# A change to a kernel

A Trainium2 kernel in raw Bass. Each change is traced through the code before it is run; then its result is given, and at the end why.

## The inputs

From the reference program:

~~~python
D_MODEL = 1024
BATCH = 1
SEQ = 256
DEPTH = 1
CHUNK = 64
Q_BLOCK = 128
SB_HEADS = 8
SB_HEAD_DIM = 64
DA_HEADS = 4
DA_HEAD_DIM = 64
SB_WIDTH = SB_HEADS * SB_HEAD_DIM
DA_WIDTH = DA_HEADS * 2 * DA_HEAD_DIM
IN_WIDTH = 3 * SB_WIDTH + 3 * DA_WIDTH
N_BRANCH = 2
ROPE_THETA = 500000.0
ROPE_DIM = DA_HEAD_DIM // 4
D_FF = ((8 * D_MODEL // 3 + 255) // 256) * 256
EPS = 1e-6
NEG_INF = -1e30
DEPTH_2 = 2
N_A = DEPTH_2 // 2
N_B = DEPTH_2 - N_A
RMS_EPS = 1e-6
FOX_HEADS = 16
FOX_HEAD_DIM = D_MODEL // FOX_HEADS
FOX_WIDTH = FOX_HEADS * FOX_HEAD_DIM
MLA_HEADS = 16
MLA_NOPE = 64
MLA_ROPE = 32
MLA_V = 64
KV_RANK = 4 * MLA_V
Q_RANK = 12 * MLA_V
ROPE_THETA_2 = 10000.0
D_FF_2 = ((8 * D_MODEL // 3 + 255) // 256) * 256
_drawn_inputs = setup_inputs
def setup_inputs(seed=0):
    out = dict(first_inputs(seed))
    for name, value in second_inputs(seed + 1).items():
        if name != "x":
            out[name + "_2"] = value
    return out
def setup_inputs(seed=0):
    import zlib
    import numpy as np
    out = dict(_drawn_inputs(seed))
    spreads = {}
    factors = {'g_q': 4.433,
     'g_k': 5.702,
     'lam_q1': 8.0,
     'lam_k2': 2.751,
     'g_sub': 4.644,
     'b_gate': 8.0,
     'g_ffn': 3.568,
     'attn_norm_2': 6.24,
     'ffn_norm_2': 3.477,
     'kv_norm_2': 8.0,
     'ckv_norm_2': 8.0,
     'cq_norm_2': 8.0,
     'final_norm_2': 2.785}
    for name, (base, spread) in spreads.items():
        noise = np.random.default_rng([zlib.crc32(name.encode()), seed]).standard_normal(out[name].shape)
        drawn = base * np.exp(spread * noise) if base else spread * noise
        out[name] = __import__('jax').numpy.asarray(drawn.astype(out[name].dtype))
    for name, factor in factors.items():
        out[name] = (out[name] * factor).astype(out[name].dtype)
    return out
~~~

## The kernel

This version passes the check below. Parts that the changes do not touch are left out, as marked.

~~~python
from contextlib import ExitStack
import numpy as np
import concourse.bass as bass
from concourse import mybir
P = 128
TOK = 256
D = 1024
NC = D // P
DFF = ((8 * D // 3 + 255) // 256) * 256
NG = DFF // 256
SLAB = 1024
SLOTS = 6
# ... lines 13 to 15 left out
HEADS = 16
# ... lines 17 to 19 left out
SB, DA, GATE, BRANCH, WOUT, FFN1 = 0, 12, 24, 40, 48, 56
FOX = FFN1 + 6 * NG
# ... lines 22 to 28 left out
GAP = UV + 2
# ... lines 30 to 44 left out
C_ID = 0
# ... lines 46 to 49 left out
C_NEG = 640
C_TRIF = 768
C_MCHUNK = 1024
C_MCAUSAL = 1408
C_COS = 1792
C_SIN = 2048
C_COLS = 2304
# ... lines 57 to 63 stand in the diff
MLA_LAST = 14
def trunk(nc, xT_d, slab_d, vec_d, con_d, pos_d, out_d):
    f32, f32r, i32 = mybir.dt.float32, mybir.dt.float32r, mybir.dt.int32
    ALU, ACT = mybir.AluOpType, mybir.ActivationFunctionType
    with ExitStack() as ctx:
        def sb(name, shape, dt=f32):
            return ctx.enter_context(nc.sbuf_tensor(name, shape, dt))
        def sem(name):
            return ctx.enter_context(nc.semaphore(name))
        stage = sb("stage", [P, SLOTS, SLAB])
        w_hi = sb("w_hi", [P, SLOTS, SLAB], f32r)
        w_lo = sb("w_lo", [P, SLOTS, SLAB], f32r)
        xT = sb("xT", [P, NC, TOK])
        a_pair = sb("a_pair", [P, NC, 2 * TOK], f32r)
        a_hi, a_lo = a_pair[:, :, 0:TOK], a_pair[:, :, TOK:2 * TOK]
        arena = sb("arena", [P, 10240])
        arena_r = sb("arena_r", [P, 8192], f32r)
        vec = sb("vec", [P, V_END])
        con = sb("con", [P, C_END])
        rB = sb("rB", [P, TOK])
        rQ = sb("rQ", [P, TOK])
        rKV = sb("rKV", [P, TOK])
        r_col = sb("r_col", [P, 2])
        sq = sb("sq", [P, 2 * TOK])
        pos = sb("pos", [P, TOK], i32)
        o_raw = sb("o_raw", [P, 2, TOK])
        forget = sb("forget", [P, 96])
        sumsq = sb("sumsq", [P, TOK])
        q_cos = sb("q_cos", [P, TOK])
        q_sin = sb("q_sin", [P, TOK])
        soft_s = sb("soft_s", [P, 2, 384])
        soft_p = sb("soft_p", [P, 2, 384])
        soft_t = sb("soft_t", [P, 2, 384])
        tmp = sb("tmp", [P, 6, TOK])
        small = sb("small", [P, 64])
        bank = [ctx.enter_context(nc.psum_tensor(f"bank{i}", [P, 512], f32)) for i in range(8)]
        def span(t, a, n):
            return t[:, a:a + n]
        def chunks(t, a, n):
            return t[:, a:a + n * TOK].rearrange("p (c t) -> p c t", t=TOK)
        sb_q, sb_k = chunks(arena, 0, 4), chunks(arena, 1024, 4)
        sb_v = span(arena, 2048, 1024).rearrange("p (t n) -> p t n", t=2)
        da_q, da_k = chunks(arena, 3072, 4), chunks(arena, 4096, 4)
        da_v = span(arena, 5120, 1024).rearrange("p (t n) -> p t n", t=2)
        gates = chunks(arena, 6144, 16)
        fox_q, fox_k = chunks(arena, 0, 8), chunks(arena, 2048, 8)
        fox_v = span(arena, 4096, 2048).rearrange("p (t n) -> p t n", t=2)
        mla_q, mla_k = chunks(arena, 0, 16), chunks(arena, 4096, 16)
        mla_v = span(arena, 8192, 2048).rearrange("p (t n) -> p t n", t=2)
        eps_v = span(arena, 8192, TOK)
        k_rope = span(arena, 3840, TOK)
        low = chunks(arena, 9216, 4)
        oa_hi, oa_lo = chunks(arena_r, 0, 4), chunks(arena_r, 1024, 4)
        ob_hi, ob_lo = chunks(arena_r, 2048, 4), chunks(arena_r, 3072, 4)
        ff_hi, ff_lo = chunks(arena_r, 0, 2), chunks(arena_r, 512, 2)
# ... lines 119 to 126 stand in the diff
        mo_hi, mo_lo = b_hi, b_lo
        wf = span(vec, V_WF, 128).rearrange("p (k h) -> p k h", h=HEADS)
        wf_split = sb("wf_split", [P, NC, 32], f32r)
        wf_hi, wf_lo = wf_split[:, :, 0:16], wf_split[:, :, 16:32]
        ident = span(con, C_ID, P)
        ones = span(con, C_ONES, P)
        eps = span(con, C_COLS, 1)
# ... lines 134 to 137 left out
        in_x = [sem(f"in_x{i}") for i in range(4)]
        in_vec, in_con, in_pos, out_done = (sem(n) for n in ("in_vec", "in_con", "in_pos", "out_done"))
        loaded = [sem(f"loaded{i}") for i in range(SLOTS)]
        hi_made, lo_made, slab_done = sem("hi_made"), sem("lo_made"), sem("slab_done")
        x_ready, ahi_ready, alo_ready = sem("x_ready"), sem("ahi_ready"), sem("alo_ready")
        bhi_ready, blo_ready = sem("bhi_ready"), sem("blo_ready")
        sum_done, r_ready, col_done, col_ready = sem("sum_done"), sem("r_ready"), sem("col_done"), sem("col_ready")
        qk_taken, v_taken = sem("qk_taken"), sem("v_taken")
        z_done, z_log, z_masked, incl_done, a_exp, a_masked, sbo_done, sbo_hi, sbo_lo = (
            sem(n) for n in ("z_done", "z_log", "z_masked", "incl_done", "a_exp", "a_masked",
                             "sbo_done", "sbo_hi", "sbo_lo"))
        g_taken, g_scaled, g_ready, branch_taken = (sem(n) for n in ("g_taken", "g_scaled", "g_ready", "branch_taken"))
        pair_sq, pair_sum, pair_r, pair_n, pair_ready = (
            sem(n) for n in ("pair_sq", "pair_sum", "pair_r", "pair_n", "pair_ready"))
        rot_done = [sem(f"rot_done{i}") for i in range(2)]
        lam_ready, lamx_ready, lamc_ready = sem("lam_ready"), sem("lamx_ready"), sem("lamc_ready")
        ds_done, ds_taken, ds_exp, dp_ready, dt_done, dt_taken, do_done, do_taken, dms_done, dr_ready, \
            dn_ready, do_hi, do_lo = (
                sem(n) for n in ("ds_done", "ds_taken", "ds_exp", "dp_ready", "dt_done", "dt_taken", "do_done",
                                 "do_taken", "dms_done", "dr_ready", "dn_ready", "do_hi", "do_lo"))
        mix_ready, mhi_ready, mlo_ready = sem("mix_ready"), sem("mhi_ready"), sem("mlo_ready")
        acc_done = sem("acc_done")
# ... lines 160 to 168 stand in the diff
            sem(n) for n in ("epsv_ready", "latms_ready", "lathi_ready", "latlo_ready", "latsum_done", "latr_ready", "latcol_done",
                             "latcol_ready"))
        uq_rotated, uq_nope, uk_taken, uv_taken, rope_ready, krope_ready = (
            sem(n) for n in ("uq_rotated", "uq_nope", "uk_taken", "uv_taken", "rope_ready",
                             "krope_ready"))
        uq_rope = [sem(f"uq_rope{i}") for i in range(8)]
        fin_made = sem("fin_made")
        trig_arg, trig_ready = sem("trig_arg"), sem("trig_ready")
# ... lines 177 to 183 stand in the diff
        def latent(i):
            if i < 6:
                return span(vec, V_CQ + i, 1), cq_hi[:, i, :], cq_lo[:, i, :]
            return span(vec, V_CKV + i - 6, 1), ckv_hi[:, i - 6, :], ckv_lo[:, i - 6, :]
        def lat_bank(i):
            return half((4, 0, 1, 2)[i % 4], 0)
        def gain(m, c):
            return span(vec, V_GAIN + 8 * m + c, 1)
# ... lines 192 to 200 left out
        def soft_bank(g):
            if g < HEADS:
                return bank[4 if g % 2 else 6]
            k = (g - HEADS) // 2
            if g % 2:
                return bank[3 if 2 * k < MLA_ROWS else 4]
            return bank[6]
# ... lines 208 to 212 left out
        def da_pair(p):
            return span(arena, (3072, 4096)[p % 2] + 2 * TOK * (p // 2), 2 * TOK)
# ... lines 215 to 229 left out
        def uq_packed(t, step):
            heads = 4 if step[0] == "R" else 2
# ... lines 232 to 245 left out
        def _(sp):
            for n in range(SLOTS):
                sp.dma_start(stage[:, n, :], slab_d[n]).then_inc(loaded[n], 16)
                if n == 0:
                    sp.dma_start(vec[:, :], vec_d).then_inc(in_vec, 16)
                    for i in range(4):
                        sp.dma_start(xT[:, 2 * i:2 * i + 2, :], xT_d[:, 2 * i:2 * i + 2, :]).then_inc(in_x[i], 16)
                if n == 4:
                    sp.dma_start(con[:, :], con_d).then_inc(in_con, 16)
                    sp.dma_start(pos[:, :], pos_d).then_inc(in_pos, 16)
            def load(n, at):
                m = n - SLOTS
                sp.wait_ge(lo_made, (uq_slab("B" + UQ_STEP[m][1]) if m in UQ_STEP else m) + 1)
                if n == GAP:
                    sp.dma_start(stage[:, n % SLOTS, 0:8], slab_d[at, :, 0:8]).then_inc(loaded[n % SLOTS], 16)
                else:
                    sp.dma_start(stage[:, n % SLOTS, :], slab_d[at]).then_inc(loaded[n % SLOTS], 16)
            def rotary_rows(g):
                sp.wait_ge(uq_rotated, g + 1)
                if g == 3:
                    sp.wait_ge(krope_ready, 16)
                for j in range(4):
                    for rows, t in zip((slice(64, 96), slice(96, 128)), uq_turned(g)):
                        sp.dma_start(mla_q[rows, 4 * g + j, :], t[32 * j:32 * j + 32, :]
                                     ).then_inc(uq_rope[2 * g + j // 2], 16)
            def ffn_loads(base, first=0):
                for n in range(base, base + 5):
                    load(n, n - first)
                with sp.Fori(0, NG - 1) as i:
                    for c, shift in enumerate((1, 1, -2, 0, 0, 0)):
                        n = base + 5 + c
                        sp.wait_ge(lo_made, i * SLOTS + (n + 1 - SLOTS))
                        sp.dma_start(stage[:, n % SLOTS, :],
# ... lines 279 to 281 left out
            def swap_halves(p):
                sp.wait_ge(pair_n, p + 1)
                if p == 0:
                    sp.wait_ge(swap_clear, 1)
                if p >= 2:
                    sp.wait_ge(pair_ready, p - 1)
                x = da_pair(p).rearrange("p (c t) -> p c t", t=TOK)
# ... lines 289 to 294 stand in the diff
                    swap_halves((6, 8, 11, 12).index(n - GATE))
# ... lines 296 to 301 stand in the diff
            for n in range(FFN2 + 6 * NG, FFN3):
                load(n, n + (0 if n < G0 else 4 if n < UK else -3 if n < GAP else -1))
                if n - UQ in (2, 8, 11, 14):
                    rotary_rows((2, 8, 11, 14).index(n - UQ))
            ffn_loads(FFN3, 1)
            for i, (c, count) in enumerate(OUT_PARTS[:-1]):
                sp.wait_ge(out_ready, i + 1)
                sp.dma_start(out_d[:, c:c + count, :], outT[:, c:c + count, :]).then_inc(out_done, 16)
            sp.wait_ge(out_done, 16 * len(OUT_PARTS))
        @block.tensor
        def _(pe):
            def mm(out, lhsT, rhs, start):
                return nc.tensor.matmul(out, lhsT, rhs, start=start, stop=True, skip_group_check=True)
# ... lines 315 to 323 left out
            def first_column_slabs(n, outs, m):
                pe.wait_ge(lo_made, n + len(outs))
                def product(i, k, low):
                    slot, w = (n + i) % SLOTS, slice(k * P, k * P + P)
# ... lines 328 to 340 left out
                for ins in last:
                    ins.then_inc(slab_done, 1)
            def column_slab(n, slot, out, hi=a_hi, lo=a_lo, kv=False):
# ... lines 344 to 348 left out
                last.then_inc(slab_done, 1)
            def row_slab(n, slot, x_hi, x_lo, first, free={}, order=range(NC), between=None):
# ... lines 351 to 357 left out
                last.then_inc(slab_done, 1)
            def last_rows(n, xs, hi_ready, lo_ready, head=4):
# ... lines 360 to 376 left out
                for c in range(head, NC):
                    for j, slot in enumerate((s0, s1)):
                        last = by_weights(slot, c * P, acc(c), *xs[j], False)
                        if c == NC - 1:
                            last.then_inc(slab_done, 1)
# ... lines 382 to 391 left out
            def qkv_slab(J, c, n, m):
# ... lines 393 to 413 left out
                last.then_inc(slab_done, 1)
# ... lines 415 to 450 left out
            def da_norm_sum(p):
# ... lines 452 to 456 left out
                mm(pair_bank(p)[:, :], con[:, C_PAIR:C_PAIR + P], sq[:, :], True).then_inc(pair_sum, 1)
            def da_scores(h):
# ... lines 459 to 461 left out
                for e in range(2):
                    r = slice(64 * e, 64 * e + 64)
# ... lines 464 to 466 left out
            def turn(probs, b):
                for i in range(3):
                    last = nc.tensor.transpose(b[:, i * P:(i + 1) * P], probs[:, i * P:(i + 1) * P], ident)
# ... lines 470 to 480 left out
                else:
                    pe.wait_ge(sbo_lo, 4)
                values(da_v, h, 128, soft_t[:, h % 2, :], half(5, 0)).then_inc(do_done, 1)
            def da_out_sum(h):
                pe.wait_ge(do_taken, h + 1)
                mm(half(1, 0), ones, sq[:, 0:TOK], True).then_inc(dms_done, 1)
# ... lines 487 to 502 stand in the diff
                if k == 0:
                    pe.wait_ge(uk_taken, 1)
                    pe.wait_ge(krope_ready, 16)
                    pe.wait_ge(latcol_ready, 1)
                    pe.wait_ge(uq_nope, 4)
                if k == 4:
                    pe.wait_ge(uk_taken, 2)
                pe.wait_ge(s_taken, HEADS + 2 * k)
                for g in (2 * k, 2 * k + 1):
                    for out, of_q, of_k in TILES:
                        last = mm(soft_bank(HEADS + g)[:, out], mla_q[:, g, of_q], mla_k[:, g, of_k], out.start == 0)
                    last.then_inc(s_done, 1)
# ... lines 515 to 526 left out
            def attend(n):
# ... lines 528 to 532 left out
                if n - 3 in FOX_AT:
                    outputs(FOX_AT[n - 3])
# ... lines 535 to 555 left out
            def wide_slab(n, slot, out):
# ... lines 557 to 561 left out
                last.then_inc(slab_done, 1)
# ... lines 563 to 631 left out
            for s in range(8):
# ... lines 633 to 647 left out
                last.then_inc(slab_done, 1)
                attend(n)
            rows_out(WOUT, lambda c: (b_hi[:, c, :], b_lo[:, c, :]), lambda c: (mhi_ready, c // 2 + 1),
                     lambda c: (mlo_ready, c // 2 + 1), head=2)
            ffn(0, FFN1)
            for J in range(4, 8):
                for c in range(6):
                    n = FOX + 6 * (J - 4) + c
                    qkv_slab(J, c, n, 2)
                    if n == FOX + 1:
                        pe.wait_ge(wf_ready, 1)
# ... lines 659 to 661 left out
                        last.then_inc(f_raw, 1)
                    if n == FOX + 2:
                        norm_sum(2)
                    if n == FOX + 3:
                        norm_cols(rB, r_ready, 3, bank[7][:, 0:2], col_done)
                    if n == FOX + 4:
                        pe.wait_ge(f_turned, 1)
                        for t in range(2):
                            last = nc.tensor.transpose(bank[7][:, 32 * t:32 * t + 32],
                                                       tmp[0:32, 0, t * P:(t + 1) * P], ident[0:32, 0:32])
# ... lines 672 to 683 stand in the diff
            ffn(1, FFN2)
            for i in range(9):
                n = DQ + i
                if i >= 4:
                    pe.wait_ge(latlo_ready, i - 3)
                if i == 0:
# ... lines 690 to 700 left out
            def keys_slab(e):
# ... lines 702 to 711 left out
                last.then_inc(slab_done, 1)
            def values_slab(e):
# ... lines 714 to 723 left out
                last.then_inc(slab_done, e - 1)
            def uq_step(step):
# ... lines 726 to 740 left out
                last.then_inc(slab_done, 1)
# ... lines 742 to 757 left out
            for c in range(NC):
# ... lines 759 to 766 left out
                else:
# ... lines 768 to 772 left out
                    last.then_inc(slab_done, 1)
# ... lines 774 to 784 left out
        def _(act):
# ... lines 786 to 790 left out
            def split_hi(n, slot, turn):
                act.wait_ge(loaded[slot], 16 * (turn + 1))
                nc.scalar.activation(w_hi[:, slot, :], stage[:, slot, :], ACT.Copy).then_inc(hi_made, 1)
            def next_hi(n):
                m = n + SLOTS
                if m < NSLAB:
                    act.wait_ge(slab_done, n + 1)
# ... lines 798 to 804 left out
                    else:
                        cols = (slice(None), m % SLOTS, slice(0, 8 if m == GAP else SLAB))
                        hi, raw = w_hi[cols], stage[cols]
                    nc.scalar.activation(hi, raw, ACT.Copy).then_inc(hi_made, 1)
# ... lines 809 to 837 left out
            def v_out(J, v, n):
                act.wait_ge(slab_done, n + 1)
                act.wait_ge(col_ready, 1 if J < 4 else 2)
                j = J % 2 if J < 4 else J - 4
                for t in range(2):
                    last = nc.scalar.activation(v[:, t, j * TOK:(j + 1) * TOK], half(V_BANK, t), ACT.Copy,
                                                scale=r_col[:, t:t + 1])
                last.then_inc(v_taken, 1)
            def latent_split(i):
                raw, (g, hi, _) = lat_bank(i), latent(i)
                act.wait_ge(slab_done, DQ + i + 1)
# ... lines 849 to 854 left out
                nc.scalar.activation(hi, raw, ACT.Copy, scale=g).then_inc(lathi_ready, 1)
# ... lines 856 to 861 left out
            def sb_high(c):
                for e in range(2):
# ... lines 864 to 866 left out
                    nc.scalar.activation(sp_hi[:, e, 0:384], soft_p[:, e, :], ACT.Copy).then_inc(sp_high, 1)
# ... lines 868 to 871 left out
            def sb_out(c):
                act.wait_ge(sbo_done, 2 * c + 2)
                nc.scalar.activation(oa_hi[:, c, :], half(5, 0), ACT.Copy).then_inc(sbo_hi, 1)
            def da_exp(h):
                act.wait_ge(ds_taken, h + 1)
                for e in range(2):
                    for t, cols in enumerate((slice(0, 128), slice(128, 384))):
                        i = 2 * e + t
                        last = nc.scalar.activation(soft_p[:, e, cols], soft_s[:, e, cols], ACT.Exp, scale=0.125,
                                                    bias=s_neg[:, i:i + 1], accum_out=s_sum[:, i:i + 1])
                last.then_inc(ds_exp, 1)
            def da_turned(h):
                act.wait_ge(dt_done, h + 1)
                nc.scalar.activation(soft_t[:, h % 2, :], bank[0][:, 0:384], ACT.Copy).then_inc(dt_taken, 1)
# ... lines 886 to 889 left out
            def da_out_norm(h):
# ... lines 891 to 893 left out
                inverse_rms(tmp[:, 4, :], half(1, 0), P).then_inc(dr_ready, 1)
            def da_out(h):
                act.wait_ge(dn_ready, h + 1)
                nc.scalar.activation(ob_hi[:, h, :], tmp[:, 5, :], ACT.Copy).then_inc(do_hi, 1)
            def exps(g):
                act.wait_ge(s_taken, g + 1)
                for t, cols in enumerate((slice(0, 128), slice(128, 384))):
                    i = 2 * (g % 2) + t
                    last = nc.scalar.activation(soft_p[:, g % 2, cols], soft_s[:, g % 2, cols], ACT.Exp,
                                                scale=0.125 if g < HEADS else rq_col[:, t:t + 1],
                                                bias=s_neg[:, i:i + 1], accum_out=s_sum[:, i:i + 1])
                last.then_inc(p_exp, 1)
            def turned(g):
                act.wait_ge(t_done, g + 1)
                nc.scalar.activation(soft_t[:, g % 2, :], bank[7][:, 0:384], ACT.Copy).then_inc(t_taken, 1)
            def out_hi(k):
                act.wait_ge(o_done, 2 * k + 2)
                nc.scalar.activation((fo_hi if k < 8 else mo_hi)[:, k % 8, :], half(5, 0), ACT.Copy).then_inc(o_hi, 1)
# ... lines 912 to 949 left out
            def silu(q, p, scaled, count):
                act.wait_ge(scaled, count)
                nc.scalar.activation(tmp[:, 2 + p, :], tmp[:, p, :], ACT.Silu).then_inc(silu_ready, 1)
            def ff_high(q, p):
                act.wait_ge(ff_made, q + 1)
                nc.scalar.activation(ff_hi[:, p, :], tmp[:, 4 + p, :], ACT.Copy).then_inc(ffhi_ready, 1)
            def low_out(n, i):
                act.wait_ge(slab_done, n + 1)
                nc.scalar.activation(low[:, i, :], half(4 + (0, 2, 1, 3)[i], 1), ACT.Copy).then_inc(low_taken, 1)
            def ffn_first(f, base):
                q = 22 * f
                for c in range(5):
                    n = base + c
                    if c == 1:
                        norm_end(2 * f + 1)
                        nc.scalar.preload_act_table_set("silu_and_others")
                        if f == 0:
                            act.wait_ge(trig_arg, 1)
                            nc.scalar.activation(q_cos[:, :], soft_s[:, 0, 0:TOK], ACT.Sin).then_inc(trig_ready, 1)
                            nc.scalar.activation(q_sin[:, :], soft_s[:, 1, 0:TOK], ACT.Sin).then_inc(trig_ready, 1)
# ... lines 970 to 978 left out
                    act.wait_ge(slab_done, n + 1)
                    split_hi(n + SLOTS, n % SLOTS, n // SLOTS + 1)
            def ffn_round(f, base, i, last=False):
                for c in range(5 if last else 6):
# ... lines 983 to 993 left out
                    if not last or n + SLOTS < NSLAB:
                        act.wait_ge(slab_done, n + 1)
# ... lines 996 to 1009 left out
            for c in range(NC):
                if c % 2 == 0:
                    act.wait_ge(in_x[c // 2], 16)
                nc.scalar.activation(a_hi[:, c, :], xT[:, c, :], ACT.Copy, scale=gain(0, c)).then_inc(ahi_ready, 1)
# ... lines 1014 to 1016 left out
            nc.scalar.activation(wf_hi, wf, ACT.Copy).then_inc(wfhi_ready, 1)
# ... lines 1018 to 1024 left out
            def pair_factor(p):
# ... lines 1026 to 1028 left out
                inverse_rms(tmp[:, 4:6, :].rearrange("p c t -> p (c t)"), pair_bank(p)[:, :], 64).then_inc(pair_r, 1)
# ... lines 1030 to 1032 left out
            for n in range(DA, GATE):
# ... lines 1034 to 1040 left out
                if n == DA:
                    nc.scalar.activation(tri, con[:, C_TRI:C_TRI + 2 * P], ACT.Copy).then_inc(tri_made, 1)
# ... lines 1043 to 1050 left out
            def gates_out(c):
# ... lines 1052 to 1054 left out
                nc.scalar.activation(x, x, ACT.Exp, scale=-1.0).then_inc(g_ready, 2)
# ... lines 1056 to 1068 left out
            for s in range(8):
# ... lines 1070 to 1072 left out
                if side:
                    act.wait_ge(mix_ready, j + 1)
                    nc.scalar.activation(b_hi[:, 2 * j:2 * j + 2, :], gates[:, 2 * j:2 * j + 2, :], ACT.Copy
                                         ).then_inc(mhi_ready, 1)
            rows_out(WOUT)
            after_rows(WOUT, 1)
# ... lines 1079 to 1083 left out
            for n in range(FOX, FOXO):
                if n == FOX + 2:
                    norm_end(2)
                if n == FOX + 5:
                    act.wait_ge(f_abs, 1)
                    log1p_exp(forget[:, 32:64]).then_inc(f_log, 1)
                if (n - FOX) % 6 == 5:
                    v_out(4 + (n - FOX) // 6, fox_v, n)
# ... lines 1092 to 1101 stand in the diff
            ffn(1, FFN2)
            norm_start(4)
            next_hi(after_ffn[1])
            next_hi(after_ffn[1] + 1)
            for i in range(9):
                n = DQ + i
                if i < 4:
                    for c in (2 * i, 2 * i + 1):
                        nc.scalar.activation(b_hi[:, c, :], xT[:, c, :], ACT.Copy, scale=gain(7, c)
# ... lines 1111 to 1121 left out
            def rope_keys():
                act.wait_ge(rope_ready, 2)
                nc.scalar.dma_start(mla_k[64:128, :, :],
                                    k_rope[64:128, :].unsqueeze(1).to_broadcast([64, HEADS, TOK])
                                    ).then_inc(krope_ready, 16)
            def values_out(e):
                act.wait_ge(slab_done, UV + e - 1)
                act.wait_ge(latcol_ready, 1)
                for t in range(2):
                    last = nc.scalar.activation(mla_v[:, t, 512 * (e - 2):512 * (e - 1)],
                                                bank[kv_banks(e)[t]][:, :], ACT.Copy, scale=r_col[:, t:t + 1])
                last.then_inc(uv_taken, 1)
            def uq_nope_out(step):
                pair = 2 * int(step[1]) + (step[0] == "B")
                act.wait_ge(slab_done, uq_slab(step) + 1)
# ... lines 1137 to 1161 left out
            for c in range(NC):
                act.wait_ge(x_ready, 8 * 5 + c + 1)
                nc.scalar.activation(squared[:, c, :], xT[:, c, :], ACT.Square).then_inc(fin_squared, 1)
                for i in {5: (0,), 7: (6, 7)}.get(c, ()):
                    nc.scalar.activation(gained[:, i, :], xT[:, i, :], ACT.Copy, scale=gain(6, i)).then_inc(fin_made, 1)
# ... lines 1167 to 1171 left out
        def _(dve):
# ... lines 1173 to 1181 left out
            def minus_hi(out, a, hi):
                return nc.vector.tensor_tensor(out, a, hi.bitcast(f32), ALU.subtract)
            def split_lo(n, slot):
                dve.wait_ge(hi_made, n + 1)
                minus_hi(w_lo[:, slot, :], stage[:, slot, :], w_hi[:, slot, :]).then_inc(lo_made, 1)
            def next_lo(n):
                m = n + SLOTS - LAG
                if m < NSLAB:
# ... lines 1190 to 1193 left out
                    else:
                        cols = (slice(None), m % SLOTS, slice(0, 8 if m == GAP else SLAB))
                        parts = w_lo[cols], stage[cols], w_hi[cols]
                    minus_hi(*parts).then_inc(lo_made, 1)
            def scaled_lo(out, x, g, hi):
                return nc.vector.scalar_tensor_tensor(out, x, g, hi.bitcast(f32), ALU.mult, ALU.subtract)
            def acc_ready(m, c, last_slab):
                if c < NC - 2:
                    dve.wait_ge(acc_done, 3 * (m - 1) + c // 2 + 1)
                else:
                    dve.wait_ge(slab_done, last_slab + 1)
            def residual(m, c, last_slab):
                acc_ready(m, c, last_slab)
                nc.vector.tensor_tensor(xT[:, c, :], xT[:, c, :], acc(c), ALU.add).then_inc(x_ready, 1)
# ... lines 1208 to 1220 left out
            def qk_out(J, c, n):
                q, k = ((sb_q, sb_k), (da_q, da_k), (fox_q, fox_k), (fox_q, fox_k))[J // 2]
# ... lines 1223 to 1225 left out
                dve.wait_ge(slab_done, n + 1)
# ... lines 1227 to 1232 left out
            def sb_softplus(c):
                for e in range(2):
                    dve.wait_ge(z_log, 2 * c + e + 1)
                    chain(nc.vector.scalar_tensor_tensor(soft_p[:, e, :], bank[6 + e][:, 0:384], 0.0,
                                                         soft_s[:, e, :], ALU.max, ALU.add))
                    own = soft_p[:, e, :].rearrange("p (b t) -> p b t", t=P)[:, 0:3:2, :]
                    below = con[:, C_TRI:C_TRI + P].unsqueeze(1).to_broadcast([P, 2, P])
                    nc.vector.scalar_tensor_tensor(own, below, 1.0, own, ALU.add, ALU.mult).then_inc(z_masked, 1)
                for e in range(2):
                    dve.wait_ge(sp_high, 2 * c + e + 1)
                    minus_hi(sp_lo[:, e, 0:384], soft_p[:, e, :], sp_hi[:, e, 0:384]).then_inc(sp_low, 1)
            def sb_out(c):
                dve.wait_ge(sbo_hi, c + 1)
# ... lines 1246 to 1252 stand in the diff
                dve.wait_ge(ds_done, h + 1)
                if h:
# ... lines 1255 to 1261 stand in the diff
                dve.wait_ge(ds_exp, h + 1)
                chain(nc.vector.reciprocal(s_inv[:, 0:4], s_sum[:, 0:4]))
                nc.vector.tensor_scalar(s_inv[:, 4:6], s_inv[:, 2:4], neg_lam, None, ALU.mult)
                for t, cols in enumerate(TILES):
                    last = nc.vector.tensor_scalar(soft_p[:, 0, cols], soft_p[:, 0, cols], s_inv[:, t:t + 1], None,
                                                   ALU.mult)
                chain(last)
                for t, cols in enumerate(TILES):
                    last = nc.vector.scalar_tensor_tensor(soft_p[:, 0, cols], soft_p[:, 1, cols],
                                                          s_inv[:, 4 + t:5 + t], soft_p[:, 0, cols], ALU.mult,
                                                          ALU.add)
                last.then_inc(dp_ready, 1)
            def da_out(h):
                dve.wait_ge(dr_ready, h + 1)
                if h:
                    dve.wait_ge(do_lo, h)
                nc.vector.scalar_tensor_tensor(tmp[:, 5, :], o_raw[:, h % 2, :], g_sub, tmp[:, 4, :], ALU.mult, ALU.mult
                                               ).then_inc(dn_ready, 1)
            def da_out_low(h):
                dve.wait_ge(do_hi, h + 1)
                minus_hi(ob_lo[:, h, :], tmp[:, 5, :], ob_hi[:, h, :]).then_inc(do_lo, 1)
            def maxima(g):
# ... lines 1284 to 1292 stand in the diff
                                            ).then_inc(s_taken, 1)
                else:
                    times(s_neg[:, i:i + 2], s_max[:, i:i + 2], rq_neg).then_inc(s_taken, 1)
            def probs(g):
                i = 2 * (g % 2)
                dve.wait_ge(p_exp, g + 1)
                chain(nc.vector.reciprocal(s_inv[:, i:i + 2], s_sum[:, i:i + 2]))
                for t, cols in enumerate(TILES):
                    last = nc.vector.tensor_scalar(soft_p[:, g % 2, cols], soft_p[:, g % 2, cols],
                                                   s_inv[:, i + t:i + t + 1], None, ALU.mult)
                last.then_inc(p_ready, 1)
            def out_low(k):
                hi, lo = (fo_hi, fo_lo) if k < 8 else (mo_hi, mo_lo)
                dve.wait_ge(o_hi, k + 1)
                minus_hi(lo[:, k % 8, :], half(5, 0), hi[:, k % 8, :]).then_inc(o_lo, 1)
            def attend_first(n):
# ... lines 1309 to 1311 left out
                if n - 2 in FOX_AT:
                    probs(2 * FOX_AT[n - 2] + 1)
                if n - 1 in FOX_AT:
                    probs(2 * FOX_AT[n - 1])
            def attend(n):
# ... lines 1317 to 1319 left out
                if n - 3 in FOX_AT:
                    out_low(FOX_AT[n - 3])
                if n in FOX_AT:
                    maxima(2 * FOX_AT[n])
                    maxima(2 * FOX_AT[n] + 1)
# ... lines 1325 to 1350 left out
            def gate(q, p, lows):
                both_halves(tmp[:, p, :], 4 + 2 * p, p, lows + 1).then_inc(gu_taken, 1)
                dve.wait_ge(gu_taken, q + 1)
                times(tmp[:, p, :], tmp[:, p, :], rB[:, :]).then_inc(gu_scaled, 1)
            def plain_gate(n, q):
                dve.wait_ge(slab_done, n + 1)
                times(tmp[:, 0, :], half(4, 0), rB[:, :]).then_inc(gu_taken, 1)
            def silu_out(q, p):
                dve.wait_ge(silu_ready, q + 1)
                times(tmp[:, p, :], tmp[:, 2 + p, :], rB[:, :]).then_inc(silu_scaled, 1)
            def up(q, p, lows, ups):
                both_halves(tmp[:, 4 + p, :], 5 + 2 * p, 2 + p, lows + 2).then_inc(up_taken, 1)
                dve.wait_ge(up_taken, ups + 1)
                dve.wait_ge(silu_scaled, q + 1)
                times(tmp[:, 4 + p, :], tmp[:, 4 + p, :], tmp[:, p, :]).then_inc(ff_made, 1)
            def plain_up(n, q, p):
                dve.wait_ge(slab_done, n + 1)
# ... lines 1368 to 1370 left out
            def ff_low(q, p):
                dve.wait_ge(ffhi_ready, q + 1)
                minus_hi(ff_lo[:, p, :], tmp[:, 4 + p, :], ff_hi[:, p, :]).then_inc(fflo_ready, 1)
# ... lines 1374 to 1438 left out
            dve.wait_ge(wfhi_ready, 1)
            minus_hi(wf_lo, wf, wf_hi).then_inc(wf_ready, 1)
            sign, sine = small[:, 6:7], con[:, C_SIN:C_SIN + TOK]
            nc.vector.tensor_tensor_reduce(out=tmp[:, 4, 0:P], in0=con[:, C_ROT:C_ROT + P], in1=con[:, C_NEG:C_NEG + P],
                                           scale=1.0, scalar=0.0, op0=ALU.mult, op1=ALU.add, accum_out=sign
# ... lines 1444 to 1452 left out
            def rotated_pair(p):
# ... lines 1454 to 1459 left out
                nc.vector.tensor_tensor(x, x, r, ALU.add).then_inc(pair_ready, 1)
# ... lines 1461 to 1474 left out
            for c in range(16):
# ... lines 1476 to 1484 left out
                dve.wait_ge(slab_done, n + 1)
# ... lines 1486 to 1494 left out
            for s in range(8):
# ... lines 1496 to 1502 left out
                dve.wait_ge(slab_done, n + 1)
# ... lines 1504 to 1522 left out
            nc.vector.tensor_scalar(cos_arg, cos_arg, 1.5707964, None, ALU.add)
            nc.vector.tensor_scalar(arg, ang, 3.1415925, -3.1415925, ALU.min, ALU.max).then_inc(trig_arg, 1)
            rows_out(WOUT)
            after_rows(WOUT, 1)
            ffn(0, FFN1)
            for n in range(FOX, FOXO):
                attend_first(n)
                J, c = 4 + (n - FOX) // 6, (n - FOX) % 6
                if n == FOX + 1:
                    dve.wait_ge(trig_ready, 2)
                if n == FOX + 3:
                    for i in range(3):
                        qk_out(4, i, FOX + i)
                if n == FOX + 4:
                    dve.wait_ge(f_raw, 1)
                    column(2, bank[7][:, 0:2])
                    times(tmp[0:32, 0, :], bank[7][0:32, TOK:2 * TOK], rB[0:32, :]).then_inc(f_turned, 1)
                if n == FOX + 5:
                    dve.wait_ge(f_done, 1)
                    for part in range(2):
                        for t in range(2):
                            out = forget[:, 16 * t:16 * t + 16]
                            last = nc.vector.tensor_tensor(
                                out, bank[7][:, 32 * t + 16 * part:32 * t + 16 * part + 16],
                                out if part else span(vec, V_BF, 16), ALU.add)
                        chain(last)
                    minus_abs(forget[:, 32:64], forget[:, 0:32]).then_inc(f_abs, 1)
                next_lo(n)
                if n == FOX + 5:
                    dve.wait_ge(f_log, 1)
                    nc.vector.scalar_tensor_tensor(forget[:, 64:96], forget[:, 0:32], 0.0, forget[:, 32:64],
# ... lines 1554 to 1564 stand in the diff
            ffn(1, FFN2)
            def key_value_low(c):
                dve.wait_ge(bhi_ready, c + 1)
                scaled_lo(b_lo[:, c, :], xT[:, c, :], gain(7, c), b_hi[:, c, :]).then_inc(blo_ready, 1)
            def mean_square(out, count):
                nc.vector.scalar_tensor_tensor(out, half(7, 0), 1.0 / count, eps_v, ALU.mult, ALU.add
                                               ).then_inc(latms_ready, 1)
            for i in range(9):
# ... lines 1573 to 1576 left out
                if i == 2:
                    dve.wait_ge(sum_done, 5)
                    nc.vector.tensor_scalar(eps_v, half(7, 0), EPS / D, EPS * EPS, ALU.mult, ALU.add
# ... lines 1580 to 1588 left out
                if i == 8:
                    b = lat_bank(8)
                    dve.wait_ge(slab_done, n + 1)
                    dve.wait_ge(r_ready, 5)
                    own, other, sign = b[64:96, :], b[96:128, :], con[96:128, C_COLS + 2:C_COLS + 3]
                    for r, of, at, op in ((slice(64, 96), q_cos, q_sin, ALU.add), (slice(96, 128), q_sin, q_cos, ALU.subtract)):
                        times(k_rope[r, :], own, of[64:96, :])
                        chain(nc.vector.scalar_tensor_tensor(tmp[r, 0, :], other, sign, at[96:128, :], ALU.mult, ALU.mult))
                        chain(nc.vector.tensor_tensor(k_rope[r, :], k_rope[r, :], tmp[r, 0, :], op))
                        times(k_rope[r, :], k_rope[r, :], rB[r, :]).then_inc(rope_ready, 1)
            def keys_out(e):
                dve.wait_ge(latr_ready, 2)
                dve.wait_ge(slab_done, UK + e + 1)
# ... lines 1602 to 1609 left out
            def uq_rope_out(g):
                dve.wait_ge(slab_done, uq_slab(f"R{g}") + 1)
# ... lines 1612 to 1640 left out
            def add_squares(c, out):
                dve.wait_ge(fin_squared, c + 2)
                nc.vector.tensor_tensor(out, squared[:, c, :], squared[:, c + 1, :], ALU.add).then_inc(fin_added, 1)
# ... lines 1644 to 1655 left out
            for c, count in OUT_PARTS:
                times(outT[:, c:c + count, :], gained[:, c:c + count, :],
                      rB[:, :].unsqueeze(1).to_broadcast([P, count, TOK])).then_inc(out_ready, 1)
        @block.gpsimd
        def _(pool):
# ... lines 1661 to 1664 left out
            def add_squares(start, count, first):
                pool.wait_ge(sq_first, first)
                for i in range(start, start + count):
# ... lines 1668 to 1670 left out
                    nc.gpsimd.tensor_tensor(sumsq[:, :], sumsq[:, :], sq[:, (i % 2) * TOK:(i % 2 + 1) * TOK],
                                            ALU.add).then_inc(sq_added, 1)
            add_squares(0, 7, 1)
            nc.gpsimd.memset(tmp[:, 0:4, :], 0.0).then_inc(swap_clear, 1)
            for part in (sp_hi, sp_lo):
                nc.gpsimd.memset(part[:, :, 384:512].bitcast(f32), 0.0).then_inc(pad_clear, 1)
            for c in range(4):
                for e in range(2):
                    pool.wait_ge(a_exp, 2 * c + e + 1)
# ... lines 1680 to 1693 stand in the diff
def _constants():
    con = np.zeros((P, C_END), np.float32)
    p, f = np.arange(P)[:, None], np.arange(P)[None, :]
    con[:, C_ID:C_ID + P] = p == f
    con[:, C_ONES:C_ONES + P] = 1
    con[:, C_PAIR:C_PAIR + P] = p // 64 == f // 64
    half = ROPE_DIM // 2
    for m in range(P):
        if m % 64 < half:
            con[m + half, C_ROT + m] = -1
        elif m % 64 < ROPE_DIM:
            con[m - half, C_ROT + m] = 1
    con[:, C_TRI:C_TRI + P] = -1.0 * (p >= f)
    con[:, C_NEG:C_NEG + P] = -1
    con[:, C_TRIF:C_TRIF + P] = -8.0 * (p <= f)
    con[:, C_TRIF + P:C_TRIF + TOK] = -8
    for at, seen in ((C_MCHUNK, f // 64 <= p // 64), (C_MCAUSAL, f <= p)):
        for b in (0, 2):
            con[:, at + b * P:at + (b + 1) * P] = np.where(seen, 0, -1e30)
    inv = np.float32(500000.0) ** (-np.arange(0, ROPE_DIM, 2, dtype=np.float32) / np.float32(ROPE_DIM))
    ang = (np.arange(TOK, dtype=np.float32)[None, :] * inv[:, None]).astype(np.float32)
    con[:, C_COS:C_COS + TOK] = 1
    for m in range(P):
        if m % 64 < ROPE_DIM:
            con[m, C_COS:C_COS + TOK] = np.cos(ang[m % half])
            con[m, C_SIN:C_SIN + TOK] = np.sin(ang[m % half])
    con[:, C_COLS] = EPS
    inv = np.float32(10000.0) ** (-np.arange(0, 16, dtype=np.float32) * np.float32(2.0) / np.float32(32))
    con[64:, C_COLS + 1] = np.tile(inv, 4)
    con[64:, C_COLS + 2] = np.repeat([1, 1, -1, 1], 16)
    return con
def _slabs(a):
    def blocks(w, k, n):
        return w.reshape(k, P, n).transpose(1, 0, 2).reshape(P, k * n)
    def cols(w, n0):
# ... lines 1729 to 1796 left out
~~~

## The check

Each version is built for the chip and then run in the instruction-level simulator with its race detector on. The run must end, and the outputs must be finite and agree with the reference within bounds. A version can fail by a data race, a semaphore race, a deadlock, NaN or inf, wrong values, a read of memory that it has not written, or a refusal by the build. The simulator fills memory that was never written with NaN and refuses most reads of bytes that still belong to an earlier tile. The race detector takes semaphore waits and drains, with what follows from them, as order. Queue order serves between TensorE's matmuls and transposes, except in the row-tile case below; on another engine it does not order a compute instruction's write after an earlier compute instruction's read, whatever the distance. It also counts as data races, when nothing orders them, two engines on one PSUM bank and 32-partition quadrant, reads included; two matmuls from different row tiles of one tiling mode into one bank and quadrant; and two Pool instructions in which different Q7 cores both read or both write the same 16 partitions, the cores being counted from each operand's start partition. A wait on an engine's compute instruction covers its earlier compute instructions. Most reads of SBUF or PSUM bytes last written under another tensor's name are refused, padding included.

## Change 1, to the kernel above

~~~diff
--- before.py
+++ after.py
@@ -57,7 +57,7 @@
 C_END = 2307
 SB_AT = {DA + 3 * c: c for c in range(4)}
 DA_AT = {GATE + 1 + 3 * h: h for h in range(4)}
-FOX_AT = {FOX + s: k for k, s in enumerate((6, 8, 10, 12, 15, 17, 21, 23))}
+FOX_AT = {FOX + s: k for k, s in enumerate((7, 9, 11, 13, 15, 17, 21, 23))}
 MLA_STEPS = "V0 V1 R1 A1 B1 R2 A2 B2 R3 A3 B3".split()
 MLA_ROWS = len(MLA_STEPS)
 MLA_AT = {2 * k: k for k in range(8)}
@@ -119,8 +119,10 @@
         fo_hi, fo_lo = chunks(arena_r, 0, 8), chunks(arena_r, 2048, 8)
         sp_hi, sp_lo = (span(arena_r, at, 1024).rearrange("p (e n) -> p e n", e=2) for at in (4096, 5120))
         tri = span(arena_r, 6144, 2 * P)
-        pick = sb("pick", [P, HEADS], f32r)
-        decay = span(arena_r, 6144, 384)
+        decay = chunks(arena, 6144, 16)
+        decay_rows = o_raw[0:HEADS, 0, :]
+        rows_d = nc.dram_tensor("decay_dram", (HEADS, TOK), f32, kind="Internal").ap()
+        bias = tmp[:, :, :].rearrange("p c t -> p (c t)").rearrange("p (i n) -> p i n", i=4)
         cq_hi, cq_lo = chunks(arena_r, 0, 6), chunks(arena_r, 1536, 6)
         ckv_hi, ckv_lo = chunks(arena_r, 3072, 2), chunks(arena_r, 3584, 2)
         b_hi, b_lo = chunks(arena_r, 4096, 8), chunks(arena_r, 6144, 8)
@@ -160,9 +162,10 @@
         low_taken, gu_taken, gu_scaled, silu_ready, up_taken, ff_made, ffhi_ready, fflo_ready = (
             sem(n) for n in ("low_taken", "gu_taken", "gu_scaled", "silu_ready", "up_taken", "ff_made", "ffhi_ready",
                              "fflo_ready"))
-        wf_ready, wfhi_ready, f_done, f_abs, f_log, f_ready, c_done, pick_ready, chi_ready, decay_ready = (
-            sem(n) for n in ("wf_ready", "wfhi_ready", "f_done", "f_abs", "f_log", "f_ready", "c_done", "pick_ready",
-                             "chi_ready", "decay_ready"))
+        wf_ready, wfhi_ready, f_done, f_abs, f_log, f_ready, c_done, rows_ready, bias_ready = (
+            sem(n) for n in ("wf_ready", "wfhi_ready", "f_done", "f_abs", "f_log", "f_ready", "c_done",
+                             "rows_ready", "bias_ready"))
+        decay_in = [sem(f"decay_in{i}") for i in range(8)]
         s_done, s_taken, p_exp, p_ready, t_done, t_taken, o_done, o_hi, o_lo = (
             sem(n) for n in ("s_done", "s_taken", "p_exp", "p_ready", "t_done", "t_taken", "o_done", "o_hi", "o_lo"))
         epsv_ready, latms_ready, lathi_ready, latlo_ready, latsum_done, latr_ready, latcol_done, latcol_ready = (
@@ -177,7 +180,8 @@
         out_ready, fin_squared, fin_added, fin_gained = (sem(n) for n in ("out_ready", "fin_squared", "fin_added", "fin_gained"))
         sq_made, sq_added, sq_first = sem("sq_made"), sem("sq_added"), sem("sq_first")
         silu_scaled = sem("silu_scaled")
-        pick_clear, f_raw, f_turned = sem("pick_clear"), sem("f_raw"), sem("f_turned")
+        f_raw, f_turned = sem("f_raw"), sem("f_turned")
+        rows_out_done = sem("rows_out_done")
         swap_clear, sine_signed = sem("swap_clear"), sem("sine_signed")
         tri_made, pad_clear, sp_high, sp_low = (sem(n) for n in ("tri_made", "pad_clear", "sp_high", "sp_low"))
         dve_step, act_step = sem("dve_step"), sem("act_step")
@@ -289,6 +293,13 @@
                 for head in (0, 64):
                     for to, at in ((head, head + 8), (head + 8, head)):
                         sp.dma_start(da_swapped(p)[to:to + 8, :, :], x[at:at + 8, :, :]).then_inc(rot_done[p % 2], 16)
+            def decay_out(k):
+                if k == 0:
+                    sp.wait_ge(rows_ready, 1)
+                    sp.dma_start(rows_d, decay_rows).then_inc(rows_out_done, 16)
+                    sp.wait_ge(rows_out_done, 16)
+                sp.dma_start(decay[:, 2 * k:2 * k + 2, :],
+                             rows_d[2 * k:2 * k + 2, :].unsqueeze(0).to_broadcast([P, 2, TOK])).then_inc(decay_in[k], 16)
             for n in range(SLOTS, FFN1):
                 load(n, n)
                 if n - GATE in (6, 8, 11, 12):
@@ -296,6 +307,8 @@
             ffn_loads(FFN1)
             for n in range(FOX, FOXO):
                 load(n, n + {1: 1, 2: -1}.get((n - FOX) % 6, 0))
+                if FOX + 15 <= n < FOX + 23:
+                    decay_out(n - FOX - 15)
             for n in range(FOXO, FFN2):
                 load(n, n)
             ffn_loads(FFN2)
@@ -487,16 +500,14 @@
             TILES = ((slice(0, 128), slice(0, P), slice(0, P)), (slice(128, 384), slice(P, TOK), slice(0, TOK)))
             def fox_scores(k):
                 pe.wait_ge(qk_taken, 16 + 2 * (k + 1))
-                pe.wait_ge(decay_ready, 2)
                 if k:
                     pe.wait_ge(s_taken, 2 * k)
                 heads = [(soft_bank(2 * k + e), 2 * k + e, slice(64 * e, 64 * e + 64)) for e in range(2)]
                 for out, of_q, of_k in TILES:
                     for b, g, r in heads:
-                        mm(b[:, out], fox_q[r, k, of_q], fox_k[r, k, of_k], out.start == 0)
-                for b, g, r in heads:
-                    r = slice(r.start, r.start + 48)
-                    mm(b[:, 0:384], pick[r, g:g + 1].to_broadcast([48, P]), decay[r, :], False).then_inc(s_done, 1)
+                        last = mm(b[:, out], fox_q[r, k, of_q], fox_k[r, k, of_k], out.start == 0)
+                        if out.start:
+                            last.then_inc(s_done, 1)
             def mla_scores(k):
                 pe.wait_ge(uq_nope, 2 * k + 2)
                 pe.wait_ge(uq_rope[k], 64)
@@ -672,12 +683,9 @@
                         last.then_inc(f_done, 1)
                     if n == FOX + 5:
                         pe.wait_ge(f_ready, 1)
-                        for r in (0, 64):
-                            out = bank[7][r:r + 16, 256:512]
-                            mm(bank[7][r:r + 16, 128:256], forget[:, 64:80], con[:, C_TRIF:C_TRIF + P], True)
-                            mm(out, forget[:, 64:80], con[:, C_TRIF:C_TRIF + TOK], True)
-                            last = mm(out[:, P:TOK], forget[:, 80:96], con[:, C_TRIF:C_TRIF + P], False)
-                        last.then_inc(c_done, 1)
+                        out = bank[7][0:HEADS, TOK:2 * TOK]
+                        mm(out, forget[:, 64:80], con[:, C_TRIF:C_TRIF + TOK], True)
+                        mm(out[:, P:TOK], forget[:, 80:96], con[:, C_TRIF:C_TRIF + P], False).then_inc(c_done, 1)
                     attend(n)
             rows_out(FOXO, lambda c: (fo_hi[:, c, :], fo_lo[:, c, :]), lambda c: (o_hi, c + 1),
                      lambda c: (o_lo, c + 1), free={0: (qk_taken, 32), 6: (v_taken, 8)})
@@ -1092,10 +1100,7 @@
                 next_hi(n)
                 if n == FOX + 5:
                     act.wait_ge(c_done, 1)
-                    act.wait_ge(pick_ready, 4)
-                    for r in (0, 64):
-                        last = nc.scalar.activation(decay[r:r + 16, :], bank[7][r:r + 16, 128:512], ACT.Copy)
-                    last.then_inc(chi_ready, 1)
+                    nc.scalar.activation(decay_rows, bank[7][0:HEADS, TOK:2 * TOK], ACT.Copy).then_inc(rows_ready, 1)
                 attend(n)
             rows_out(FOXO)
             after_rows(FOXO, 3)
@@ -1246,7 +1251,7 @@
                 minus_hi(oa_lo[:, c, :], half(5, 0), oa_hi[:, c, :]).then_inc(sbo_lo, 1)
             def masked_max(i, b, mask, s, cols):
                 return nc.vector.tensor_tensor_reduce(
-                    out=s[:, cols], in0=b[:, cols], in1=con[:, mask + cols.start:mask + cols.stop], scale=1.0,
+                    out=s[:, cols], in0=b[:, cols], in1=mask[:, cols], scale=1.0,
                     scalar=-3.0e38, op0=ALU.add, op1=ALU.max, accum_out=s_max[:, i:i + 1])
             TILES = (slice(0, 128), slice(128, 384))
             def da_max(h):
@@ -1255,7 +1260,7 @@
                     dve.wait_ge(ds_exp, h)
                 for e in range(2):
                     for t, cols in enumerate(TILES):
-                        last = masked_max(2 * e + t, bank[6 + e], C_MCHUNK, soft_s[:, e, :], cols)
+                        last = masked_max(2 * e + t, bank[6 + e], span(con, C_MCHUNK, 384), soft_s[:, e, :], cols)
                 chain(last)
                 nc.vector.tensor_scalar(s_neg[:, 0:4], s_max[:, 0:4], -0.125, None, ALU.mult).then_inc(ds_taken, 1)
             def da_probs(h):
@@ -1284,9 +1289,12 @@
                 dve.wait_ge(s_done, g + 1)
                 if g >= 2:
                     dve.wait_ge(p_exp, g - 1)
-                i = 2 * (g % 2)
+                i, mask = 2 * (g % 2), span(con, C_MCAUSAL, 384)
+                if g < HEADS:
+                    dve.wait_ge(bias_ready, g + 1)
+                    mask = bias[:, g % 4, :]
                 for t, cols in enumerate(TILES):
-                    last = masked_max(i + t, soft_bank(g), C_MCAUSAL, soft_s[:, g % 2, :], cols)
+                    last = masked_max(i + t, soft_bank(g), mask, soft_s[:, g % 2, :], cols)
                 chain(last)
                 if g < HEADS:
                     nc.vector.tensor_scalar(s_neg[:, i:i + 2], s_max[:, i:i + 2], -0.125, None, ALU.mult
@@ -1554,11 +1562,6 @@
                                                    ALU.min, ALU.subtract).then_inc(f_ready, 1)
                 if n >= FOX + 3 and c < 4:
                     qk_out(J, c, n)
-                if n == FOX + 5:
-                    dve.wait_ge(chi_ready, 1)
-                    for a in (0, 64):
-                        minus_hi(decay[a + 32:a + 48, :], bank[7][a:a + 16, 128:512], decay[a:a + 16, :]
-                                 ).then_inc(decay_ready, 1)
                 attend(n)
             rows_out(FOXO)
             after_rows(FOXO, 3)
@@ -1680,14 +1683,15 @@
                     below(soft_t[:, e, :]).then_inc(a_masked, 1)
             for m in range(1, 5):
                 add_squares(add_index(m), 7, m + 1)
-                if m == 1:
-                    pool.wait_ge(slab_done, WOUT + NC)
-                    nc.gpsimd.memset(decay[:, :].bitcast(f32), 0.0)
-                    nc.gpsimd.memset(pick[:, :].bitcast(f32), 0.0).then_inc(pick_clear, 1)
-                    pool.wait_ge(pick_clear, 1)
-                    for a in range(0, P, 32):
-                        nc.gpsimd.tensor_copy(pick[a:a + 16, :], ident[a:a + 16, a:a + 16]).then_inc(pick_ready, 1)
-                        pool.wait_ge(pick_ready, a // 32 + 1)
+                if m == 2:
+                    for g in range(HEADS):
+                        pool.wait_ge(decay_in[g // 2], 16)
+                        if g >= 4:
+                            pool.wait_ge(s_taken, g - 3)
+                        for cols, keys in ((slice(0, P), slice(0, P)), (slice(P, 384), slice(0, TOK))):
+                            last = nc.gpsimd.tensor_tensor(bias[:, g % 4, cols], decay[:, g, keys],
+                                                           con[:, C_MCAUSAL + cols.start:C_MCAUSAL + cols.stop], ALU.add)
+                        last.then_inc(bias_ready, 1)
             add_squares(add_index(5) - 6, 5, 6)
             add_squares(add_index(5) - 1, 1, 7)
             add_squares(add_index(5), 7, 8)
~~~

### Trace

1. Hunks in order.
   - `FOX_AT` moves its first four entries from 6, 8, 10, 12 to 7, 9, 11, 13.
   - `pick` and the `arena_r` form of `decay` go. New names are `decay` (arena from 6144), `decay_rows` (`o_raw`), `rows_d` (DRAM) and `bias` (all of `tmp`).
   - Semaphores: `pick_ready`, `chi_ready`, `decay_ready` and `pick_clear` go. `rows_ready`, `bias_ready`, `decay_in[8]` and `rows_out_done` come.
   - SP gains `decay_out(k)`, called after the loads of FOX+15 to FOX+22.
   - `fox_scores` loses its decay matmul and its `decay_ready` wait; `s_done` moves to the second tile.
   - The cumulative matmul writes only `bank[7][0:16, 256:512]`.
   - ACT copies that into `decay_rows`.
   - `masked_max` takes an AP as mask; `da_max` passes `span(con, C_MCHUNK, 384)`; `maxima` uses `bias` for g < 16.
   - DVE loses the low part of decay.
   - Pool loses the `pick` block and gains sixteen bias rows after `add_squares` for m = 2.

2. Shapes and space. `decay` covers 6144 + 16*256 = 10240, exactly the arena width. `tmp` holds 6*256 = 1536 = 4*384 columns, so the rearrangement divides. SBUF shrinks by `pick`. Semaphores grow by 11 - 4 = 7; the visible lists come to roughly 140. Pool reads `decay` and `con` in SBUF and writes `tmp` in SBUF, with no PSUM operand. DVE still has one PSUM tensor input, `soft_bank(g)`, beside SBUF `bias`.

3. Does the arithmetic still give the forget bias? `forget[:, 64:80]` against TRIF gives -8 times the running sum for keys 0 to 127 and -8 times the whole sum for 128 to 255. The second matmul adds the second half's sums into `out[:, P:TOK]`. The first matmul has start and covers those columns, so the bits are set and the second adds. For query tile 0 the old bias used keys 0:128, for tile 1 keys 0:256. The Pool pairs `(0:128, keys 0:128)` and `(128:384, keys 0:256)` are the same. `C_MCAUSAL` blocks 0 and 2 hold the triangle and block 1 holds zero, as `maxima` added before. Scaling by 0.125 later turns -8 into -1. Values agree.

4. `s_done` counting. `out.start` is 0 for the first tile and 128 for the second, so the increment falls once per head, e = 0 then e = 1. For k = 0 the count reaches 1 after bank 6 is complete, and 2 after bank 4. The Trainium skill's TensorE page says matmuls complete in program order, so the first tile is covered. Row tiles 0 and 64 write different banks, 6 and 4, so no bank is shared between them. The second tile, without start, finds clear bits in columns 128:384 and overwrites.

5. Is a deadlock possible through the load queue? `maxima(0)` runs in DVE `attend(FOX+7)` and waits `bias_ready` 1, hence `decay_in[0]`, hence SP past `load(FOX+15)`. That load waits `lo_made` >= FOX+10. Before `attend(FOX+7)`, DVE has run `next_lo(FOX+7)`, giving index FOX+13-LAG and count FOX+14-LAG. The wait is met for LAG up to 4. The line defining LAG is left out. ACT supplies the hi half of FOX+9 in `next_hi(FOX+3)`. For k = 1 at n = 9: needed FOX+11, available FOX+16-LAG. For k = 7 at n = 23: needed FOX+17, available FOX+30-LAG. The first trip is tightest, with slack for any usual lag.

6. Other links in that chain. `rows_ready` comes from ACT at n = FOX+5, after PE `c_done`, after DVE `f_ready` in the same iteration; none depends on SP reaching FOX+15. SP waits only `rows_ready` and its own `rows_out_done`, so the chain is open-ended.

7. Bias slots. Slot g % 4 is rewritten after `s_taken >= g - 3`. For g = 4 that is 1, the increment that follows the chained reads of `maxima(0)`. For g = 15 it is 12, after `maxima(11)`. `maxima(g)` waits `bias_ready >= g + 1`, and the increment sits on the second of the two Pool adds. The reader may touch partitions written by any core, but a semaphore wait stands between. The two adds write disjoint columns from partition 0 each, so each core stays in its own partitions. This place closes in both directions.

8. Does anything else still use `tmp` when Pool writes? DVE writes `tmp[0:32, 0, :]` at FOX+4, and PE transposes from it before `f_done`. Pool's first write follows `decay_in[0]`, SP, `rows_ready`, ACT, `c_done`, PE; PE's transposes are earlier in its queue, and its `f_ready` wait covers DVE up to then, including the reads of `ff_low` from the first FFN. Lines inside `qk_out` are left out; nothing printed shows a use of `tmp` there. Later, `ffn(1)` writes `tmp` after PE has consumed the last attention products, which need `s_taken` 16.

9. Arena overlaps. `gates` shares 6144 up and was last read for `b_hi` and its low half before WOUT. `low` at 9216 shares decay rows 12 to 15. The first FFN's low reads are on DVE before `f_ready`, so the decay DMA follows them. The second FFN's `low_out` follows `p_exp` work that waited `s_taken`, hence Pool's last read through `bias_ready` 16. `fox_v` ends at 6144, and `fox_q`, `fox_k` lie below. The tensor name stays `arena`.

10. DRAM round trip. `rows_d` is written once, then `sp.wait_ge(rows_out_done, 16)` stands before the first broadcast read. The Trainium skill's DMA page says only the full increment shows landed data and that queue order does not; the wait supplies it, and later reads come after it on SP. Each `decay_in[k]` has one DMA and one threshold, 16, so no mixed increments arise. The source repeats through step 0 and the destination names each element once with partitions in dim 0. `decay_rows` was last used by `da_out`, whose `dn_ready` ACT has waited on long before.

11. Removed waits. `decay_ready` formerly ordered PE after DVE's read of bank 7. Now ACT alone reads bank 7, after `c_done`. The next full write is `turn` there, which needs `p_ready`, `p_exp`, `s_taken`, `bias_ready`, `decay_in` and `rows_ready`; that reaches ACT's copy. `fox_scores(0)` writes banks 6 and 4; PE waited `f_ready` at FOX+5, covering DVE readers of the previous phase, and `f_ready` followed `f_log` on ACT. `pick_clear` and the memsets lost their consumers together.

12. Shifted schedule. Spacing stays 2 for k = 0 to 5, already the spacing before. At n = 15 the last two entries are 13 and 15: `probs(7)` in `attend_first`, then `maxima(8)`, the same pattern as 12 with 10 earlier. `qk_taken` for k = 2 needs 22, produced within J = 5 by FOX+9, and k = 2 runs at FOX+11. Values for k = 0 are wanted at FOX+10, after `v_out` at FOX+5. Parts of `attend` and the slab banks are left out; entries 15, 17, 21, 23 were at odd steps before.

13. Weighing. The riskiest new access is DVE's read of `bias[:, g % 4, :]` over recycled `tmp`, closed by `dve.wait_ge(bias_ready, g + 1)` and, backwards, `pool.wait_ge(s_taken, g - 3)`. The remaining exposure is the hidden LAG, which would have to exceed 4 to lock, and unseen uses of `tmp`. The forecast is that the version should pass.

Verdict before the run: it passes the check (chance of passing: 84 in 100).

### Result

The version passed the check. It also gave the right result on a Trainium2 chip.

## Why change 1 passed

A near version deadlocked:

~~~text
DeadlockException: Deadlock detected!
simulate(): machine quiescent with 32 timeline(s) still parked — deadlock:
  core 0 I-2981: parked on SemWait { wait: SyncWait { sync_type: semaphore, id: 196, ant_name: Some("p_ready"), wait_mode: sem_ge_imm, wait_value: Some(1), wait_reg: None }, receive_overhead_ns: 29 }
  core 0 I-310: parked on SemWait { wait: SyncWait { sync_type: semaphore, id: 115, ant_name: Some("lo_made"), wait_mode: sem_ge_imm, wait_value: Some(135), wait_reg: None }, receive_overhead_ns: 0 }
[cut]
~~~

From that version to this one:

~~~diff
--- before.py
+++ after.py
@@ -1686,5 +1686,5 @@
                 if m == 2:
                     for g in range(HEADS):
-                        pool.wait_ge(decay_in[g // 2], 32)
+                        pool.wait_ge(decay_in[g // 2], 16)
                         if g >= 4:
                             pool.wait_ge(s_taken, g - 3)
~~~

The easiest place to break was the count Pool waits for before its first bias row. `decay_out(k)` issues one DMA with `then_inc(decay_in[k], 16)`, and nothing else printed increments that semaphore, so it ends at 16. `pool.wait_ge(decay_in[g // 2], 16)` is met exactly when that broadcast has landed. The Trainium skill's DMA page says only the full increment shows this.

The near version waits for 32, which can never come. Pool stops at g = 0, `bias_ready` stays 0, `maxima(0)` holds DVE at FOX + 7, and `probs(0)` never gives `p_ready`. That is the message's first wait, `p_ready` at 1, likely in PE's transposes.

The second wait is likely SP's. NG is 11, so FOX is 122, and `lo_made` 135 is what `load(FOX + 18)` needs. If so, the first DMAs of `decay_in` had been issued by then, and the loads were not what held Pool.

Slot reuse is kept by `pool.wait_ge(s_taken, g - 3)` and the read by `dve.wait_ge(bias_ready, g + 1)`. The rule on counts comes from the code; the printed message shows only what follows from its breach, since no wait on `decay_in` is among its printed lines.

The trace in hindsight. The forecast was right. Step 10 decided the point the near run tests: "Each `decay_in[k]` has one DMA and one threshold, 16". Steps 6 and 7 closed the rest of that chain.

Step 12 is false where it says "Spacing stays 2 for k = 0 to 5, already the spacing before". The old entries 12 and 15 are 3 apart; the change shortens that gap to 2.

Steps 5, 8 and 12 rested on left-out lines: LAG, uses of `tmp`, and parts of `attend`. The pass settles that LAG does not lock the loads. If the second parked wait is SP's, `lo_made` stood at 134 with DVE held after `next_lo(FOX + 7)`, so LAG is likely 2, within the bound of 4.

To carry over. When a change routes data through a DMA with its own semaphore, add up every increment that semaphore can receive and compare the total with each wait's threshold. Then check that the issuing queue reaches that DMA without needing the waiter.
